# A change to a kernel

A Trainium2 kernel in Tile. Each change is traced through the code before it is run; then its result is given, and at the end why.

## The inputs

From the reference program:

~~~python
D_MODEL = 1024
BATCH = 1
SEQ = 512
DEPTH = 2
GRID_W = 64
CTX_LEN = 256
QBLOCK = 128
DIFF_HEADS = 4
DIFF_QK_DIM = 64
DIFF_V_DIM = 2 * DIFF_QK_DIM
DIFF_WIDTH = DIFF_HEADS * DIFF_V_DIM
S5_WIDTH = 512
S5_GROUP = 16
S5_GROUPS = S5_WIDTH // S5_GROUP
S5_STATE = 64
WIN_Q_HEADS = 8
WIN_KV_HEADS = 2
WIN_HEAD_DIM = 64
WIN_GROUP = WIN_Q_HEADS // WIN_KV_HEADS
WIN_WIDTH = WIN_Q_HEADS * WIN_HEAD_DIM
WINDOW = 128
ROPE_DIM = 64
N_BRANCHES = 3
D_FF = 4 * D_MODEL
ROPE_BASE = 10000.0
EPS = 1e-6
NEG_INF = -1e30
IN_WIDTHS = (2 * DIFF_HEADS * DIFF_QK_DIM, 2 * DIFF_HEADS * DIFF_QK_DIM, DIFF_WIDTH, S5_WIDTH,
             WIN_WIDTH, WIN_KV_HEADS * WIN_HEAD_DIM, WIN_KV_HEADS * WIN_HEAD_DIM, N_BRANCHES * D_MODEL)
D_IN = sum(IN_WIDTHS)
kernel_name = 'hybrid_diffattn_s5_swa_prefix_dit'
~~~

The reference program's inputs, by name, type and shape:

~~~text
x: float32 [1, 512, 1024]
c: float32 [1, 1024]
ctx: float32 [1, 256, 1024]
c_ctx: float32 [1024]
w_mod: float32 [2, 1024, 6144]
b_mod: float32 [2, 6144]
norm1_g: float32 [2, 1024]
norm2_g: float32 [2, 1024]
w_in: float32 [2, 1024, 5888]
diff_q_norm_g: float32 [2, 64]
diff_k_norm_g: float32 [2, 64]
diff_lam_q1: float32 [2, 64]
diff_lam_k1: float32 [2, 64]
diff_lam_q2: float32 [2, 64]
diff_lam_k2: float32 [2, 64]
diff_out_norm_g: float32 [2, 128]
s5_lambda_re: float32 [2, 2, 32, 64]
s5_lambda_im: float32 [2, 2, 32, 64]
s5_log_dt: float32 [2, 2, 32]
s5_b_re: float32 [2, 2, 32, 64, 16]
s5_b_im: float32 [2, 2, 32, 64, 16]
s5_c_re: float32 [2, 2, 32, 16, 64]
s5_c_im: float32 [2, 2, 32, 16, 64]
s5_d: float32 [2, 512]
s5_w_glu: float32 [2, 512, 512]
win_q_norm_g: float32 [2, 64]
win_k_norm_g: float32 [2, 64]
win_sink: float32 [2, 8]
w_proj_diff: float32 [2, 512, 1024]
w_proj_s5: float32 [2, 512, 1024]
w_proj_win: float32 [2, 512, 1024]
w_out: float32 [2, 1024, 1024]
w_ff1: float32 [2, 1024, 4096]
w_ff2: float32 [2, 4096, 1024]
~~~

## The kernel

This version passes the check below. Parts that the changes do not touch are left out, as marked.

~~~python
import math
from contextlib import ExitStack
import numpy as np
import concourse.bass as bass
import concourse.tile as tile
from concourse import mybir
FT = mybir.dt.float32
FR = mybir.dt.float32r
I32 = mybir.dt.int32
AF = mybir.ActivationFunctionType
OP = mybir.AluOpType
AX = mybir.AxisListType.X
PSUM = bass.MemoryType.PSUM
D = 1024
# ... lines 15 to 17 left out
T = NC_ + NL
# ... lines 19 to 25 left out
class Clk:
# ... lines 27 to 33 left out
        self.held = set()
# ... lines 35 to 57 left out
    def start(self, e, outs, ins, same=None):
        t = self.eng[e]
        same = same or e
# ... lines 61 to 108 left out
    def dma(self, e, o, i):
        t = self.start(e, [o], [i], "D")
# ... lines 111 to 114 left out
        for _, c in list(o.ap):
# ... lines 116 to 119 left out
        self.done("D", self.bw + 900.0, 0.0, [o], [i])
# ... lines 121 to 128 left out
    def fresh(self, tag, bufs, tile_ap):
        q = self.tags.setdefault(tag, [])
        if len(q) >= bufs:
# ... lines 132 to 134 left out
            for _, c in list(tile_ap.ap)[1:]:
# ... lines 136 to 142 left out
def _free(ap):
    n = 1
    for _, c in list(ap.ap)[1:]:
        n *= c
    return n
class Eng:
    def __init__(self, ck, e, real):
        self.ck, self.e, self.real = ck, e, real
    def __getattr__(self, name):
        f = getattr(self.real, name)
        def call(*args, **kw):
# ... lines 154 to 164 left out
            if self.e == "ACT":
                ptr = any(hasattr(kw.get(k), "ap") for k in ("scale", "bias"))
                c = (52.0 if any(a.space == PSUM for a in ins) else 93.0) + 0.833 * n + (93.0 if ptr else 0.0) + (93.0 if "accum_out" in kw else 0.0)
            elif self.e == "PO":
# ... lines 169 to 179 left out
class Prog:
# ... lines 181 to 188 left out
    def fire(self, name):
        self.events.add(name)
# ... lines 191 to 216 left out
def the_kernel(tc, A, out, dbg=None):
    nc = tc.nc
    P = Prog(tc, A, out, dbg)
    ck = P.ck
    V, S, PO, SY = (Eng(ck, e, r) for e, r in (("DVE", nc.vector), ("ACT", nc.scalar), ("PO", nc.gpsimd), ("SP", nc.sync)))
    fire = P.fire
    def rdy(*aps):
        return (ck.ready(*aps),)
    def rdp(*aps):
        return (ck.ready(*aps) + 300.0,)
    def idle(e, slack):
        return (ck.eng[e] - slack,)
    st = ExitStack()
    st.enter_context(tc.manual_schedule())
    cst = st.enter_context(tc.tile_pool(name="cst", bufs=1))
    cp_ = st.enter_context(tc.tile_pool(name="cp", bufs=30))
    wrp = st.enter_context(tc.tile_pool(name="wrp", bufs=10))
    wp = st.enter_context(tc.tile_pool(name="wp", bufs=2))
    gp_ = st.enter_context(tc.tile_pool(name="gp", bufs=6))
    xp_ = st.enter_context(tc.tile_pool(name="xp", bufs=6))
    op_ = st.enter_context(tc.tile_pool(name="op", bufs=3))
    mp_ = st.enter_context(tc.tile_pool(name="mp", bufs=2))
    sp = st.enter_context(tc.tile_pool(name="sp", bufs=8))
    ps = st.enter_context(tc.tile_pool(name="ps", bufs=2, space=PSUM))
    def new(pool, shape, dt, tag, name, bufs):
        t = pool.tile(shape, dt, tag=tag, name=name, bufs=bufs)
        ck.fresh(tag, bufs, t)
        return t
    def ct(name, dt=FT):
        return new(cp_, [128, 1024], dt, "C", name, 30)
    def gt_(n, name, dt=FT):
        return new(gp_, [128, 512], dt, "g", name, 6)[:, 0:n]
    def xt_(n, name, dt=FT):
        return new(xp_, [128, 776], dt, "x", name, 6)[:, 0:n]
    def ot_(n, name, dt=FT):
        return new(op_, [128, 512], dt, "o", name, 3)[:, 0:n]
    def small(n, name, dt=FT, th="g", bufs=4):
        return new(sp, [128, 8], dt, f"{th}_{name}", name, bufs)[:, 0:n]
    def pmm(name):
        return new(ps, [128, 512], FT, "mm", name, 2)
    def ptr(name):
        return new(ps, [128, 512], FT, "tr", name, 2)
    def psc(name):
        return new(ps, [128, 1024], FT, "sc", name, 2)
# ... lines 261 to 265 left out
        def matmul(o, lhsT, rhs, **kw):
            n = _free(rhs)
            if rhs.dtype == FR:
                c = max(103.0, 0.4233 * n)
            else:
                c = max(201.0, 1.676 * n) * (0.5 if 2 < o.ap[0][1] <= 64 else 1.0)
            r = nc.tensor.matmul(o, lhsT=lhsT, rhs=rhs, **kw)
            ck.op("PE", c, [o], [lhsT, rhs], 197.0, r)
            return r
        @staticmethod
        def transpose(o, i, idn):
            r = nc.tensor.transpose(o, i, idn)
            ck.op("PE", 109.0, [o], [i], 197.0, r)
            return r
    PE = TE
    def tt(e, o, a, b, op):
        return e.tensor_tensor(out=o, in0=a, in1=b, op=op)
    def stt(o, a, s, b, op0, op1):
        return V.scalar_tensor_tensor(o, a, s, b, op0=op0, op1=op1)
# ... lines 285 to 289 left out
    def act(o, a, f=AF.Copy, **kw):
        return S.activation(o, a, f, **kw)
    def put(dst, src):
        yield (rdy(src)[0] + 500.0,)
        SY.dma_start(dst, src)
    def slack(t0=[0.0]):
# ... lines 296 to 299 left out
    def rsqrt_steps(src, n, mul, w, out):
        x, a, b, y2, wi, y = [w[:, n * i:n * i + n] for i in range(6)]
        ts(x, src, mul, EPS, OP.mult, OP.add)
        yield rdy(x)
        wi, y = wi.bitcast(I32), y.bitcast(I32)
        V.tensor_scalar(wi, x.bitcast(I32), 1, None, op0=OP.arith_shift_right)
        yield rdy(wi)
        V.tensor_scalar(y, wi, -1.0, 1597463007.0, op0=OP.mult, op1=OP.add)
        y = y.bitcast(FT)
        for i in range(3):
            yield rdy(y)
            tt(V, a, y, y, OP.mult)
            yield rdy(a)
            stt(b, a, -0.5, x, OP.mult, OP.mult)
            yield rdy(b)
# ... lines 315 to 327 stand in the diff
    rope = cst.tile([128, 3, 4, 32], FT, name="rope")
    id16 = cst.tile([128, 16], FT, name="id16")
    sgn = cst.tile([128, 1], FT, name="sgn")
    ones = cst.tile([128, 1], FT, name="ones")
    gains = cst.tile([128, 4, 64], FT, name="gains")
    sink = cst.tile([128, 2, 8], FT, name="sink")
    nsink = cst.tile([128, 2, 8], FT, name="nsink")
    qss = cst.tile([128, 48], FT, name="qss")
# ... lines 336 to 347 left out
    def bcast_row(dst, src, n):
        SY.dma_start(dst, bass.AP(tensor=src.tensor, offset=src.offset, ap=[[0, 128], [1, n]]))
# ... lines 350 to 354 left out
    def vec_c(cst_):
        V.memset(sgn[0:64], 1.0)
        V.memset(sgn[64:128], -1.0)
        V.memset(ones, 1.0)
        pv = ptr("pvec2")
        PE.transpose(pv[:, 0:16], cst_[0:16], ident[0:16, 0:16])
        cw = cst.tile([128, 2, 16], FT, name="cw")
        act(cw[:, 0], pv[:, 0:16], AF.Tanh, scale=0.5)
        stt(cw[:, 1], cw[:, 0], 1.0, pv[:, 0:16], OP.add, OP.mult)
        ts(cv.rearrange("p k v -> p v k"), cw[:, 1].rearrange("p (v k) -> p v k", v=2), 0.5)
    def vec_l_loads():
# ... lines 366 to 372 left out
        PE.transpose(pv[:, 0:128], vst, ident)
        PE.transpose(pv[:, 128:130], vs2[0:2], ident[0:2, 0:2])
        V.tensor_copy(vecT, pv[:, 0:130])
    def vec_rest():
# ... lines 377 to 392 left out
        V.reduce_sum(lsum, lp[:, 0:256].rearrange("p (a d) -> p a d", d=64), axis=AX)
# ... lines 394 to 396 left out
        tt(V, neglam, lex[:, 2:4], lex[:, 0:2], OP.subtract)
# ... lines 398 to 410 left out
        def g(self, k, t0, n):
            if t0 >= NC_:
                return self.L[k // 2][:, k % 2, t0 - NC_:t0 - NC_ + n]
            return self.C[k // 4][:, k % 4, t0:t0 + n]
# ... lines 415 to 420 left out
        def g(self, k, t0, n):
            if t0 >= NC_:
                return self.L[k // 2][:, k % 2, t0 - NC_:t0 - NC_ + n]
            return self.C[:, k, t0:t0 + n]
# ... lines 425 to 446 left out
    def mod_start(ld, ahead):
        pm = [psc("pmod") for i in range(2)]
        ws = [next(ld) for i in range(ahead)]
        yield rdy(cv)
        for k in range(8):
            w = ws.pop(0)
            for i in range(2):
                yield rdy(w[i])
                for c in (0, 512):
                    PE.matmul(pm[i][0:2, c:c + 512], lhsT=cv[:, k], rhs=w[i][:, c:c + 512], start=k == 0, stop=k == 7)
# ... lines 457 to 462 left out
        yield rdy(pm[0])
        for c in (0, 512):
            for i in range(2):
                (act, V.tensor_copy)[i](row[i][0:2, c:c + 512], pm[i][0:2, c:c + 512])
        for c in (0, 4):
            for i in range(2):
                for m in range(c, c + 4):
                    PE.transpose(pt[:, 16 * i + 2 * m:16 * i + 2 * m + 2], row[i][0:2, 128 * m:128 * m + 128], ident[0:2, 0:2])
# ... lines 471 to 473 left out
        fire("mod00")
    def mod_thread(l, jobs, step):
        items = [(f0, vecs, k) for (f0, vecs) in jobs for k in range(8)]
        q = []
        def load(i):
            f0, vecs, k = items[i]
            w = new(mp_, [128, 256], FT, "mraw", "mraw", 3)
# ... lines 481 to 484 left out
        for i, (f0, vecs, k) in enumerate(items):
# ... lines 486 to 491 left out
            yield idle("PO", step)
            nv = 256 * len(vecs)
            if k == 0:
                acc = new(mp_, [128, 512], FT, "macc", "macc", 1)[:, 0:nv]
            t_ = acc if k == 0 else gt_(nv, "mtmp")
            for v in vecs:
                act(t_[:, 256 * v:256 * v + 256], w, scale=cv[:, k, v:v + 1])
            if k:
                tt(PO, acc, acc, t_, OP.add)
            if k == 7:
                yield (rdy(acc)[0] + 5000.0,)
                pm = ptr("pm")
                for i_ in range(nv // 128):
                    PE.transpose(pm[:, 128 * i_:128 * i_ + 128], acc[:, 128 * i_:128 * i_ + 128], ident)
                ms = small(4, "msum", bufs=1)[:, 0:nv // 128]
                V.reduce_sum(ms, pm[:, 0:nv].rearrange("p (a b) -> p a b", b=128), axis=AX)
# ... lines 508 to 511 left out
                if f0 == 1792:
                    fire(f"mod{l}a")
        fire(f"mod{l}")
    def norm_scale(l, which, vecs):
        p = 1 if which == 0 else 4
        for v in vecs:
            stt(nsc[:, l, which, :, v], mod[:, l, 8 * p:8 * p + 8, v], 1.0,
                ngain[:, l, which], OP.add, OP.mult)
    class Sq:
        def __init__(self, n):
            self.n, self.k, self.done = n, 0, 0
            P.cnt[2] += 1
            self.ev = f"sq{P.cnt[2]}"
            self.acc = gt_(n, "nacc")
        def add(self, x):
            P.spawn(1, self.adds(x))
        def adds(self, x):
            yield rdy(x)
            if self.k == 0:
                self.k = 1
                act(self.acc, x, AF.Square)
            else:
                sq = gt_(self.n, "nsq")
                act(sq, x, AF.Square)
                yield rdy(sq)
                tt(V, self.acc, self.acc, sq, OP.add)
            self.done += 1
            if self.done == 8:
                fire(self.ev)
    def norm(l, which, h, ahi, alo, t0, n, v, ev, sq):
        p = 0 if which == 0 else 3
        nt = n // 128
        yield sq.ev
# ... lines 545 to 556 stand in the diff
            stt(afs[k], h.g(k, t0, n), nsc[:, l, which, k, v:v + 1], rb[:, 0:n], OP.mult, OP.mult)
        first(0)
# ... lines 559 to 568 stand in the diff
        xn = Act("xn")
        for (t0, n, v, r, ev) in groups:
            rb = ptr("prb")
            for i in range(n // 128):
                PE.transpose(rb[:, 128 * i:128 * i + 128], r[:, i:i + 1].to_broadcast([128, 128]), ident)
            rbs = gt_(n, "nrb")
            act(rbs, rb[:, 0:n])
            for k in range(8):
                yield rdy(rbs)
                tt((V, PO)[k % 2], xn.g(k, t0, n), h.g(k, t0, n), rbs, OP.mult)
        yield "mod00"
        a = P.a1 = (Act("ah", FR), Act("al", FR))
        fire("a1")
        def first(k, t0, n, v):
            x = xn.g(k, t0, n)
            ts(x, x, nsc[:, 0, 0, k, v:v + 1], mod[:, 0, k, v:v + 1], OP.mult, OP.add)
            act(a[0].g(k, t0, n), x)
        for (t0, n, v, r, ev) in groups:
            first(0, t0, n, v)
            for k in range(8):
                yield 300.0
                if k < 7:
# ... lines 591 to 597 stand in the diff
    GEV = 1
    def plain(ap2, r0, k, c0, n):
        v = ap2[r0:r0 + 128 * k, c0:c0 + n].rearrange("(k p) n -> p k n", p=128)
        return (k, n, lambda a, hk: [(lambda rv: rv, v[:, a:a + hk])])
    def spec_wq(l, j):
        W = A["w_in"][l]
# ... lines 604 to 657 left out
    def w_issue():
# ... lines 659 to 663 left out
        raw = new(wrp, [128, 512], FT, "wraw", "wraw", 10)
        rv = raw.rearrange("p (k n) -> p k n", k=hk)
        for (dst, src) in srcs(qi * hk, hk):
            SY.dma_start(dst(rv), src)
# ... lines 668 to 671 left out
    class Wq:
        def __init__(self, k):
            self.hk, self.t = k // 4, []
        def __getitem__(self, ix):
            _, k, c = ix
            return self.t[k // self.hk][:, k % self.hk, c]
    subs = []
    def w_sub():
        while subs:
            a = subs.pop(0)
            tt(PO if ck.eng["PO"] + 600.0 < ck.eng["DVE"] else V, *a, OP.subtract)
    def w_split():
# ... lines 684 to 686 left out
        k, n, _ = specs[cur[2]]
        if cur[0] is None:
            cur[0] = (new(wp, [128, 2048], FR, "whi", "whi", 2), Wq(k))
            cur[1] = 0
        hi, lo = cur[0]
        raw = ring.pop(0)
        s = slice(512 * cur[1], 512 * cur[1] + 512)
        wlo = new(wrp, [128, 512], FR, "wraw", "wlo", 10)
        act(hi[:, s], raw)
        w_sub()
        subs.append((wlo, raw, hi[:, s].bitcast(FT)))
        lo.t.append(wlo.rearrange("p (k n) -> p k n", k=k // 4))
        cur[1] += 1
        if cur[1] == 4:
            ready_w.append((hi.rearrange("p (k n) -> p k n", k=k), lo))
# ... lines 702 to 707 left out
    def wpump(n=1):
        for _ in range(n):
            w_split()
    def pump(t0=[0.0]):
# ... lines 712 to 723 left out
    def mm_fm(po, w, wk, c0, a, ak, t0, n, evs=None):
        whi, wlo = w
        ahi, alo = a
        m = len(wk)
        for i in range(m):
            if evs:
                yield evs[i]
            for j, (x, y) in enumerate(((whi, ahi), (whi, alo), (wlo, ahi))):
                PE.matmul(po, lhsT=x[:, wk[i], c0:c0 + 128], rhs=y.g(ak[i], t0, n),
                          start=i == 0 and j == 0, stop=i == m - 1 and j == 2)
            if i < m - 1 and slack():
                pump()
                yield 0.0
    R8 = list(range(8))
# ... lines 738 to 748 left out
    def s5_params():
# ... lines 750 to 757 left out
        def rest():
            return idle("DVE", 300.0)
        def vexp(o, x, a, b, ki):
# ... lines 761 to 764 left out
            stt(b, a, -0.693145751953125, x, OP.mult, OP.add)
            stt(b, a, -1.42860682030941723212e-6, b, OP.mult, OP.add)
# ... lines 767 to 776 left out
        ki1 = gt_(1, "ki1", I32)
        yield from vexp(dte, dt, e1, e2, ki1)
        q = [pu[:, 128 + 64 * i:192 + 64 * i] for i in range(12)]
        ki = gt_(64, "ki", I32)
# ... lines 781 to 788 left out
        stt(r, a, -1.5703125, ang, OP.mult, OP.add)
        stt(r, a, -4.837512969970703125e-4, r, OP.mult, OP.add)
        stt(r, a, -7.549789948768648e-8, r, OP.mult, OP.add)
# ... lines 792 to 794 left out
        stt(a, b, -4.0, a, OP.mult, OP.add)
# ... lines 796 to 808 left out
        stt(ab, a, -1.0, a, OP.mult, OP.max)
# ... lines 810 to 903 left out
    def s5_tables(l):
# ... lines 905 to 983 left out
        def back(E, d, CA, GP):
# ... lines 985 to 995 left out
            for g in range(4):
                lo = 128 * g + (112 if d == 0 else 0)
# ... lines 998 to 1031 left out
    def s5_rot(l, lead):
        if l == 0:
            yield "n1l0"
        for E in range(8):
# ... lines 1036 to 1059 left out
            if E % 2:
                yield 3000.0
                fire(f"tc{l}_{E // 2}")
    def s5_main(l, need_ctx):
# ... lines 1064 to 1085 left out
        def stage_a(i):
# ... lines 1087 to 1090 left out
            PO.tensor_copy(z["ur"][:, :, 0:CCH], z["u"][:, :, CCH - 1::-1])
            PO.tensor_copy(z["ur"][:, :, CCH:NCH], z["u"][:, :, NCH - 1:CCH - 1:-1])
# ... lines 1093 to 1099 left out
        def stage_b(i):
# ... lines 1101 to 1115 left out
            tt(PO, t1, Z[:, :, 0:96], co[:, :, 0:96], OP.mult)
# ... lines 1117 to 1119 left out
            z["ss"] = ss = xb[:, 388:772].rearrange("p (g d c) -> p g d c", g=2, d=2)
            sz, s1 = [x_.rearrange("p (g d) c -> p g d c", g=2) for x_ in (sw, t1)]
            tt(V, ss[:, :, 0], s1[:, :, 0], sz[:, :, 0], OP.add)
            if need_ctx:
                tt(V, ss[:, :, 1, CCH - 1::-1], s1[:, :, 1, 0:CCH], sz[:, :, 1, 0:CCH], OP.add)
            tt(V, ss[:, :, 1, NCH - 1:CCH - 1:-1], s1[:, :, 1, CCH:NCH], sz[:, :, 1, CCH:NCH], OP.add)
        def stage_f(i):
            z = step[i]
            ue, Tt, H, ss = z["u"], z.pop("T"), z.pop("H"), z.pop("ss")
            z["py"] = py = z["ps"][:, 512:512 + n].rearrange("p (g c) -> p g c", g=2)
            for g in range(2):
                PE.matmul(py[:, g], lhsT=Tt[:, g], rhs=ue[:, g, c0:], start=True, stop=False)
                PE.matmul(py[:, g], lhsT=H[:, g, 0], rhs=ss[:, g, 0, c0:], start=False, stop=False)
                PE.matmul(py[:, g], lhsT=H[:, g, 1], rhs=ss[:, g, 1, c0:], start=False, stop=True)
        def stage_g(i):
# ... lines 1135 to 1139 left out
            stt(y2, y2, 1.0, y, OP.add, OP.mult)
        def stage_h(i):
# ... lines 1142 to 1145 left out
            stt(y, y2, 1.0, y, OP.add, OP.mult)
# ... lines 1147 to 1152 left out
        def steps(i):
# ... lines 1154 to 1161 left out
            yield rdp(z["ss"])
            fire(f"s5s{l}_{i}")
# ... lines 1164 to 1168 left out
            fire(f"s5e{l}_{i}")
            del step[i]
            left[Q] -= 1
            if left[Q] == 0:
                yield rdy(quart[Q][0])
                store(Q)
                fire(f"s5q{l}_{Q}")
        yield f"su{l}"
        for i in range(16):
            if i % 4 == 0:
                yield f"ta{l}_{i // 4}"
                yield f"tc{l}_{i // 4}"
                load_q(i // 4)
            if i > 1:
                yield f"s5e{l}_{i - 2}"
            load(i)
            P.spawn(3, steps(i))
        for Q in range(4):
            yield f"s5q{l}_{Q}"
        fire(f"s5{l}")
    def tm_group(w, a, t0):
        po = pmm("ptm")
        ahi, alo = a
        for i in range(2):
            for k in range(8):
                for j, (x, y) in enumerate(((ahi, w[0]), (alo, w[0]), (ahi, w[1]))):
# ... lines 1195 to 1204 left out
    def qk_evac(*args):
        ev = f"fin{P.fins}"
        P.fins += 1
        pend.append(ev)
        P.spawn(1, qk_steps(*args, ev))
    def qk_steps(po, l, gi, t0, dst, nh, split, j, ev):
# ... lines 1211 to 1213 left out
        sq = gt_(2 * n, "sq")
        keep(sq, po)
        act(sq.rearrange("p (t c) -> p t c", t=2), pv_, AF.Square)
        lat = t0 >= NC_
        tix = (t0 - NC_) // 128 if lat else 4
        if split:
            ss = small(2 * nh, "qks", bufs=2)
        else:
            ss = qss[:, 24 * j + 4 * tix:24 * j + 4 * tix + 8]
        yield rdy(sq)
        V.reduce_sum(ss, sq.rearrange("p (h d) -> p h d", d=64), axis=AX)
        qn = gt_(2 * n, "qn")
        tt(V, q4(qn), pv_.rearrange("p t (h d) -> p t h d", d=64),
           gains[:, gi].unsqueeze(1).unsqueeze(1).to_broadcast([128, 2, nh, 64]), OP.mult)
        keep(qn)
        free(po)
        fire(ev + "r")
        qr = qn
        if lat:
            qt = tix
            qsn = sq
            for hf in range(2):
                tt(PO, q4(qsn)[:, :, :, 32 * hf:32 * hf + 32], q4(qn)[:, :, :, 32 - 32 * hf:64 - 32 * hf],
                   rope[:, 1 + hf, qt:qt + 2].unsqueeze(2).to_broadcast([128, 2, nh, 32]), OP.mult)
            for hf in range(2):
                x_ = q4(qr)[:, :, :, 32 * hf:32 * hf + 32]
                tt(PO, x_, x_, rope[:, 0, qt:qt + 2].unsqueeze(2).to_broadcast([128, 2, nh, 32]), OP.mult)
        if split:
            rw = new(sp, [128, 48], FT, "g_rq", "rq", 2)[:, 0:12 * nh]
            rs = small(2 * nh, "rs", bufs=2)
            yield from rsqrt_steps(ss, 2 * nh, 1.0 / 64, rw, rs)
# ... lines 1245 to 1247 left out
        free(sq)
        if split:
            qh = qr.rearrange("p (h d) -> p h d", d=64)
            tt(V, qh, qh, rs.unsqueeze(2).to_broadcast([128, 2 * nh, 64]), OP.mult)
# ... lines 1252 to 1254 left out
        for b in range(nb):
            for i in range(2):
                PE.transpose(pt[:, 256 * b + 128 * i:256 * b + 128 * i + 128], qr[:, n * i + 128 * b:n * i + 128 * b + 128], ident)
        free(qn)
        if split:
# ... lines 1260 to 1262 left out
            for h in range(nh)[::-1]:
                k2 = dst(h)
                tt(V, k2[64:128], pt[64 * (h % 2):64 * (h % 2) + 64, 256 * (h // 2):256 * (h // 2) + 256],
                   k2[0:64].bitcast(FT), OP.subtract)
# ... lines 1267 to 1269 left out
        fire(ev)
    def gemm_in(l, a, need_ctx, kv_ev):
# ... lines 1272 to 1274 left out
        R = {}
        def do_su():
            for j in range(2):
                w = wnext()
                for (t0, n) in ((NC_, NL), (0, NC_)):
                    for m in range(2):
                        f0 = 256 * j + 128 * m
# ... lines 1282 to 1288 stand in the diff
                        act(sv, po.rearrange("p (c j) -> p j c", j=8))
                        P.spawn(1, put(su_d[l][f0:f0 + 128, :, t0 // 8:(t0 + n) // 8], sv))
                        pump()
                        yield 0.0
            yield 1200.0
            fire(f"su{l}")
        def do_qk(gi, dst, groups, split=False):
# ... lines 1296 to 1308 left out
        def q_norms(kind):
            w = gt_(288, "rqw")
            y = gt_(48, "rqy")
            nz = 48 if need_ctx else 40
            yield from rsqrt_steps(qss[:, 0:nz], nz, 1.0 / 64, w, y[:, 0:nz])
            for i in range(2):
                ts(qrs[:, kind, i, 0:nz], y[:, 0:nz], (0.125, -0.125)[i])
        def do_gates(j0, j1):
            for j in range(j0, j1):
                w = wnext()
                for m in range(2):
                    for (t0, n) in (((NC_, NL), (0, NC_)) if need_ctx else ((NC_, NL),)):
# ... lines 1321 to 1323 left out
                        yield from mm_fm(po, w, R8, 128 * m, a, R8, t0, n)
                        tgt = gt_(n, "tgt")
# ... lines 1326 to 1343 left out
        class VV:
            pass
# ... lines 1346 to 1351 left out
        if not need_ctx:
            V.memset(qss[:, 16:24], 1.0)
# ... lines 1354 to 1357 left out
        fire(f"diff_in{l}")
# ... lines 1359 to 1363 left out
        for t0 in AG:
# ... lines 1365 to 1376 left out
        fire(f"win_in{l}")
        yield from do_gates(NGATE[l], 12)
    def slot(tag, bufs):
        q = ck.tags.get(tag, [])
        return (min([ck.last(n) for n in q if n not in ck.held] or [0.0]) if len(q) >= bufs else 0.0,)
    def keep(*aps):
        ck.held.update(a.name for a in aps)
    def free(*aps):
        ck.held.difference_update(a.name for a in aps)
    class Unit:
        def drive(self):
            us = self.us
            for i, u in enumerate(us):
# ... lines 1390 to 1392 left out
                if i > 1:
                    yield us[i - 2].ev + "d"
                yield u.ev + "q"
                yield rdp(u.q2)
                for m in range(2):
                    if i:
                        yield us[i - 1].ev + f"e{m}"
                    yield slot("sc", 2)
                    s_ = u.qk(m)
                    keep(s_)
                    P.spawn(1, u.soft(m, s_))
                free(u.q2)
                if i + 2 < len(us):
                    P.spawn(1, us[i + 2].prep())
            for u in us[-2:]:
                yield u.ev + "d"
        def hi_lo(self, parts):
            for (hi, hi2, lo, lo2, q) in parts:
                act(hi, q)
                act(hi2, q)
            yield rdy(self.q2[:, 0])
            for (hi, hi2, lo, lo2, q) in parts:
                for o in (lo, lo2):
                    tt(PO, o, q, hi.bitcast(FT), OP.subtract)
            fire(self.ev + "q")
        def evac(self, pt, p, nb, name):
            for b0 in range(0, nb, 4):
# ... lines 1420 to 1422 left out
                for b in range(b0, b1):
                    PE.transpose(tr[:, 128 * (b - b0):128 * (b - b0) + 128], p[:, 128 * b:128 * b + 128], ident)
                (V.tensor_copy if b0 else act)(pt[:, 128 * b0:128 * b1], tr[:, 0:128 * (b1 - b0)])
    def diff_attn(l, need_ctx):
# ... lines 1427 to 1429 left out
        tiles = [(NC_ + 128 * i, T) for i in range(4)] + ([(0, NC_), (128, NC_)] if need_ctx else [])
        class U(Unit):
            us = []
            def __init__(self, t0, nk, hd, shared):
                self.t0, self.nk, self.hd, self.sh = t0, nk, hd, shared
                self.ev = f"da{l}_{len(self.us)}"
                tix = (t0 - NC_) // 128 if t0 >= NC_ else 4 + t0 // 128
                self.rs = [[qrs[:, 0, i, 24 * m + 4 * tix + hd:24 * m + 4 * tix + hd + 1] for i in range(2)] for m in range(2)]
                self.e = [None, None]
                self.us.append(self)
            def prep(self):
                self.sm = small(8, "sm", th="x")
                self.q2 = q2 = gt_(512, "q2", FR).rearrange("p (s m t) -> p s m t", s=2, m=2)
                keep(q2)
# ... lines 1444 to 1455 left out
            def soft(self, m, s_):
                sm, rs = self.sm, self.rs[m]
                yield rdy(s_)
                mx, nb = sm[:, 4 + m:5 + m], sm[:, 6 + m:7 + m]
                V.reduce_max(mx, s_, axis=AX)
                yield rdy(mx)
                tt(V, nb, mx, rs[1], OP.mult)
                yield rdy(nb)
                self.e[m] = e = xt_(self.nk, f"de{m}")
                act(e, s_, AF.Exp, scale=rs[0], bias=nb, accum_out=sm[:, m:m + 1])
                keep(e)
                free(s_)
                fire(self.ev + f"e{m}")
                if m == 0:
                    return
                yield self.ev + "e0"
# ... lines 1472 to 1475 left out
                stt(rho, sm[:, 0:1], rc[:, 1:2], neglam[:, l:l + 1], OP.mult, OP.mult)
                yield rdy(rho)
                p = self.e[0]
                stt(p, e, rho, p, OP.mult, OP.add)
                free(e)
                yield rdp(p)
                nb = self.nk // 128
                pt = xt_(self.nk, "dpt")
                keep(pt)
                yield from self.evac(pt, p, nb, "dtr")
                free(p)
                yield rdp(pt)
                yield slot("tr", 2)
                hd, sh = self.hd, self.sh
                if not sh:
                    sh.update(osb=ot_(512, "osb"), n=0)
                osb = sh["osb"]
# ... lines 1493 to 1500 left out
                free(pt)
                act(osb[:, 128 * hd:128 * hd + 128], o, scale=rc[:, 0:1])
                sh["n"] += 1
                fire(self.ev + "d")
                if sh["n"] == 4:
                    P.spawn(1, self.post(osb))
            def post(self, osb):
                sq = gt_(512, "dsq")
                act(sq, osb, AF.Square)
                yield rdy(sq)
                ss = small(8, "dss", th="x", bufs=2)
                ss, rs = ss[:, 0:4], ss[:, 4:8]
# ... lines 1513 to 1529 left out
        for (t0, nk) in tiles:
            sh = {}
# ... lines 1532 to 1534 left out
    def win_attn(l, need_ctx):
# ... lines 1536 to 1538 left out
        tiles = [(NC_ + 128 * i, i) for i in range(4)] + ([(0, None), (128, None)] if need_ctx else [])
        cnt = [0]
        class U(Unit):
# ... lines 1542 to 1572 left out
            def soft(self, v, s_):
# ... lines 1574 to 1583 left out
                V.reduce_max(mx, s_, axis=AX)
                yield rdy(mx)
                ts(nbias, mx, self.rs[v][1], nsink[:, l, hd:hd + 1], OP.mult, OP.min)
                yield rdy(nbias)
                e = xt_(self.nk, f"we{v}")
                act(e, s_, AF.Exp, scale=self.rs[v][0], bias=nbias, accum_out=sm[:, 0:1])
                keep(e)
                free(s_)
                act(sm[:, 1:2], sink[:, l, hd:hd + 1], AF.Exp, bias=nbias)
                fire(self.ev + f"e{v}")
# ... lines 1594 to 1600 left out
                pt = xt_(self.nk, f"wpt{v}")
                keep(pt)
                yield from self.evac(pt, e, nb + 2, "wtr")
                free(e)
                self.pt[v] = pt
                if v == 0:
                    fire(self.ev + "p")
                    return
                yield self.ev + "p"
                yield rdp(*self.pt)
                yield slot("tr", 2)
                sh = self.sh
                if not sh:
                    sh.update(yt=ot_(512, "wyo"), n=0)
                yt = sh["yt"]
# ... lines 1616 to 1621 left out
                free(*self.pt)
                act(yt[:, 128 * self.g_:128 * self.g_ + 128], o)
                sh["n"] += 1
                fire(self.ev + "d")
                if sh["n"] == 4:
                    P.spawn(1, self.post(yt))
            def post(self, yt):
                yield from put(yw_d[l][:, :, self.t0:self.t0 + 128], yt.rearrange("p (h t) -> p h t", h=4))
                cnt[0] += 1
                if cnt[0] == len(tiles):
                    fire(f"yw{l}")
        for (t0, qi) in tiles:
            sh = {}
            for g in range(4):
                u = U(t0, qi, g, sh)
        yield from u.drive()
    def y_thread(l, src, ctx, ev, done, wait=()):
        for w_ in wait:
            yield w_
        yield ev
        yr = Act4("yr", FT, ctx)
        groups = ((NC_, NL), (0, NC_)) if ctx else ((NC_, NL),)
        for (t0, n) in groups:
            for k in (0, 2):
                SY.dma_start(yr.two(k, t0, n), src[:, k:k + 2, t0:t0 + n])
        yh, yl = Act4("yh", FR, ctx), Act4("yl", FR, ctx)
        for (t0, n) in groups:
            for k in range(4):
                yield rdy(yr.g(k, t0, n))
                act(yh.g(k, t0, n), yr.g(k, t0, n))
                tt(V, yl.g(k, t0, n), yr.g(k, t0, n), yh.g(k, t0, n).bitcast(FT), OP.subtract)
        P.ys[done] = (yh, yl)
        fire(done)
    def glu(l, need_ctx):
        evs = []
        def glu_out(th, v, ph, pl, ev):
            yield rdy(th)
            stt(th, th, 1.0, v, OP.add, OP.mult)
            xv = th.rearrange("p (j c) -> p j c", j=8)
            ph = ph.rearrange("p (c j) -> p j c", j=8)
            pl = pl.rearrange("p (c j) -> p j c", j=8)
            yield rdy(th)
            act(ph, xv, scale=0.25)
            yield rdy(ph)
            stt(pl, xv, 0.25, ph.bitcast(FT), OP.mult, OP.subtract)
            fire(ev)
        src = ys_d[l]
# ... lines 1669 to 1671 left out
        for (t0, n) in groups:
# ... lines 1673 to 1675 left out
            for k in range(4):
                SY.dma_start(gr.g(k, t0, n).rearrange("p (j c) -> p j c", j=8),
                             src[128 * k:128 * k + 128, :, t0 // 8:(t0 + n) // 8])
            for k in range(4):
                yield rdy(gr.g(k, t0, n))
                act(gh.g(k, t0, n), gr.g(k, t0, n))
                tt(V, gl.g(k, t0, n), gr.g(k, t0, n), gh.g(k, t0, n).bitcast(FT), OP.subtract)
            for m in range(4):
                v = gr.g(m, t0, n)
                pz = pmm("pz")[:, 0:n]
                yield from mm_fm(pz, w, R4, 128 * m, (gh, gl), R4, t0, n)
                if len(evs) > 1:
                    yield evs[-2]
                th = gt_(n, "glu_t")
                act(th, pz, AF.Tanh, scale=0.25)
                evs.append(f"glu{l}_{len(evs)}")
                P.spawn(1, glu_out(th, v, yh.g(m, t0, n), yl.g(m, t0, n), evs[-1]))
                pump()
                yield 0.0
        for e in evs:
            yield e
        P.ys[l] = (yh, yl)
    def merge(l, need_ctx):
# ... lines 1699 to 1702 left out
        def tload():
            if pos[0] < len(items):
                br, mo, t0, n = items[pos[0]]
                tg = gt_(n, "tgl")
# ... lines 1707 to 1712 left out
        def fin(ma, hi, lo):
            yield rdy(ma)
            act(hi, ma, scale=0.5)
            yield rdy(hi)
            stt(lo, ma, 0.5, hi.bitcast(FT), OP.mult, OP.subtract)
            left[0] -= 1
            if left[0] == 0:
                fire(f"mrg{l}")
        tload()
        tload()
        for b in range(3):
# ... lines 1724 to 1734 left out
            for ch in range(2):
                w = wnext()
                for mi in range(4):
                    mo = 4 * ch + mi
                    for (t0, n) in groups:
                        tg = tgs.pop(0)
                        po = pmm("pp")[:, 0:n]
                        yield from mm_fm(po, w, R4, 128 * mi, y, R4, t0, n)
                        ma = macc.g(mo, t0, n)
                        if b == 0:
                            stt(ma, tg, 1.0, po, OP.add, OP.mult)
                        else:
                            stt(tg, tg, 1.0, po, OP.add, OP.mult)
                            tt(PO if b == 1 else V, ma, ma, tg, OP.add)
# ... lines 1749 to 1755 left out
    def upd(h, mo, t0, n, po, l, part, v, old=None):
        stt(h.g(mo, t0, n), po, mod[:, l, 8 * part + mo, v:v + 1], h.g(mo, t0, n) if old is None else old, OP.mult, OP.add)
# ... lines 1758 to 1761 left out
    def ffn(l, h, f, groups, evs, after):
        hid = {}
        def ff1(j, first):
# ... lines 1765 to 1770 left out
                def g(self, k, t0, n):
                    if t0 >= NC_:
                        return hl[self.s][:, k, t0 - NC_:t0 - NC_ + n]
                    return hc[:, k, self.s, t0:t0 + n]
            hi, lo = HH(0), HH(1)
            hid[j] = (hi, lo)
            gr = [(t0, n, ev) for (t0, n, v), ev in zip(groups, evs)]
            if not first and l == 1:
# ... lines 1779 to 1788 stand in the diff
                act(hi.g(i, t0, n), r)
                tt(V, lo.g(i, t0, n), r, hi.g(i, t0, n).bitcast(FT), OP.subtract)
                pump()
                yield 0.0
        def ff2(e, last):
            class HH:
                def __init__(self, s):
                    self.s = s
                def g(self, k, t0, n):
                    return hid[2 * e + k // 2][self.s].g(k % 2, t0, n)
            a = (HH(0), HH(1))
            full = groups if l == 0 else [(NC_, NL, 0)]
            for gi, gr in enumerate([(g_,) for g_ in groups] if last else [full]):
                sq = Sq(gr[0][1]) if last and l == 0 else None
                PUMP[0] = 900.0 if last and gr[0][1] < NL else 1900.0
                for ch in range(2):
                    w = wnext()
                    for mi in range(4):
                        for (t0, n, v) in gr:
                            po = fps("pf2", t0 == 0, n)
                            yield from mm_fm(po, w, R4, 128 * mi, a, R4, t0, n)
                            upd(h, 4 * ch + mi, t0, n, po, l, 5, v)
                            if sq:
                                sq.add(h.g(4 * ch + mi, t0, n))
                            pump()
                            yield 0.0
                if last:
                    after(gi, sq)
        yield from ff1(0, True)
        yield from ff1(1, False)
        for e in range(8):
            if e < 7:
                yield from ff1(2 * e + 2, False)
            yield from ff2(e, e == 7)
            if e < 7:
                yield from ff1(2 * e + 3, False)
    def out_tokens(h, t0, n):
        for i in range(n // 128):
            for k0 in range(0, 8, 4):
                pt = ptr("pout")
                for k in range(4):
                    PE.transpose(pt[:, 128 * k:128 * k + 128], h.g(k0 + k, t0 + 128 * i, 128), ident)
                o = gt_(512, "oo")
# ... lines 1832 to 1837 left out
    def main():
        xs = []
        s5 = s5_thread()
        next(s5)
        cst_ = vec_c_loads()
        ld = start_loads(xs)
        P.spawn(6, mod_start(ld, 4))
        P.spawn(4, s5)
        yield rdy(cst_)
        vec_c(cst_)
        h = Act("h0")
        ss0 = small(6, "ss0", bufs=1)
        def stats(x, i):
            sqj = ct("sqj")
            act(sqj, x, AF.Square, accum_out=ss0[:, i:i + 1])
        def norm0():
            yield rdy(ss0)
            rw = new(sp, [128, 48], FT, "g_rq", "rq", 2)
            rs = small(6, "rs", bufs=2)
            yield from rsqrt_steps(ss0, 6, 1.0 / D, rw, rs)
            yield from norm_first(h, rs)
        for i in range(6):
            x = xs[i]
            yield rdy(x)
            for c in (0, 4):
                pt = ptr("pxt")
                for k in range(4):
                    PE.transpose(pt[:, 128 * k:128 * k + 128], x[:, 128 * (c + k):128 * (c + k) + 128], ident)
# ... lines 1866 to 1883 left out
        for l in range(2):
            need_ctx = l == 0
            a = P.a1
            for i in range(4):
                if l == 0 and i < 2:
                    SY.dma_start(h_d[l][:, 4 * i:4 * i + 4, 0:NC_], h.C[i])
                SY.dma_start(h_d[l][:, 2 * i:2 * i + 2, NC_:T], h.L[i])
# ... lines 1891 to 1898 stand in the diff
            yield f"mod{l}"
            m = P.m[l]
            groups = [(NC_, NL, 0), (0, NC_, 1)] if need_ctx else [(256, 256, 0), (512, 256, 0)]
            evs = [f"n2_{l}_{i}" for i in range(2)]
            norm_scale(l, 1, (0, 1) if need_ctx else (0,))
            h = f = None
            olds = []
            oitems = [(mo, t0, n) for (t0, n, v) in groups for mo in range(8)]
# ... lines 1907 to 1913 stand in the diff
            oload()
            for gi, (t0, n, v) in enumerate(groups):
                sq = Sq(n)
                PUMP[0] = 1900.0 if n == NL else 900.0
                for j in range(4):
                    w = wnext()
                    for i in range(2):
# ... lines 1921 to 1923 left out
                        yield from mm_fm(po, w, R8, 128 * i, m, R8, t0, n)
                        upd(h, 2 * j + i, t0, n, po, l, 2, v, olds.pop(0))
                        sq.add(h.g(2 * j + i, t0, n))
# ... lines 1927 to 1931 left out
                P.spawn(0, norm(l, 1, h, f[0], f[1], t0, n, v, evs[gi], sq))
                pump()
                yield 0.0
            if l == 0:
                def after(gi, sq):
                    if gi == 0:
                        P.a1 = (Act("a1h", FR), Act("a1l", FR))
                    t0, n, v = groups[gi]
                    def nrm():
                        yield "mod1a"
                        if gi == 0:
                            norm_scale(1, 0, (0, 1))
                        yield from norm(1, 0, h, P.a1[0], P.a1[1], t0, n, v, ("n1l1", "n1c1")[gi], sq)
                    P.spawn(0, nrm())
                P.spawn(2, mod_thread(1, [(256 * i, (0, 1)) for i in range(8)] + [(2048 + 256 * i, (0,)) for i in range(16)], 1000.0))
                fire("ffn0")
            else:
                def after(gi, sq):
                    t0, n, v = groups[gi]
                    P.spawn(0, out_tokens(h, t0, n))
            PUMP[0] = 1900.0
            yield from ffn(l, h, f, groups, evs, after)
            PUMP[0] = 1900.0
            f = None
    def Act4x(s, need_ctx, l):
# ... lines 1957 to 1962 left out
    def s5_thread():
# ... lines 1964 to 1966 left out
        yield "ffn0"
# ... lines 1968 to 1991 left out
_INS = ['x', 'c', 'ctx', 'c_ctx', 'w_mod', 'b_mod', 'norm1_g', 'norm2_g', 'w_in',
# ... lines 1993 to 1996 left out
def kernel(**inputs):
# ... lines 1998 to 2001 left out
    src = {n: np.ascontiguousarray(inputs[n]) for n in _INS}
    src.update(_consts())
    for name, a in src.items():
        arrays[f"in_{name}_dram"] = a
        aps[name] = nc.dram_tensor(f"in_{name}_dram", a.shape, mybir.dt.from_np(a.dtype), kind="ExternalInput").ap()
# ... lines 2007 to 2011 left out
~~~

## The check

Each version is built for the chip and then run in the instruction-level simulator with its race detector on. The run must end, and the outputs must be finite and agree with the reference within bounds. A version can fail by a data race, a semaphore race, a deadlock, NaN or inf, wrong values, a read of memory that it has not written, or a refusal by the build. The simulator fills memory that was never written with NaN and refuses most reads of bytes that still belong to an earlier tile. Tile gives a tile its slot at its first write; tiles of one tag take their slots in the order in which the code first writes them, while other ready work may be reordered; a deadlock over slots is found when the kernel is built.

## Change 1, to the kernel above

~~~diff
--- before.py
+++ after.py
@@ -315,13 +315,6 @@
             o = out if i == 2 else (y2 if i == 0 else wi.bitcast(FT))
             stt(o, b, 1.5, y, OP.add, OP.mult)
             y = o
-    def rsqrt(src, n, mul, th):
-        m = 8 if th == "g" else 4
-        w = new(sp, [128, 6 * m], FT, f"{th}_rq", "rq", 1)[:, 0:6 * n]
-        o = small(n, "rs", th=th, bufs=2)
-        for _ in rsqrt_steps(src, n, mul, w, o):
-            pass
-        return o
     ident = cst.tile([128, 128], FT, name="ident")
     SY.dma_start(ident, A["k_ident"])
     masks = cst.tile([128, 2, 128], FT, name="masks")
@@ -545,12 +538,17 @@
         yield rdy(sq.acc)
         pm = ptr("pnm")
         for i in range(nt):
-            PE.matmul(pm[:, i:i + 1], lhsT=sq.acc[:, 128 * i:128 * i + 128], rhs=ones, start=True, stop=True)
-        rs = rsqrt(pm[:, 0:nt], nt, 1.0 / D, "n")
+            PE.transpose(pm[:, 128 * i:128 * i + 128], sq.acc[:, 128 * i:128 * i + 128], ident)
+        w = new(sp, [128, 32], FT, "n_rq", "rq", 1)
+        ss, rs = w[:, 24:24 + nt], w[:, 28:28 + nt]
+        V.reduce_sum(ss, pm[:, 0:n].rearrange("p (a b) -> p a b", b=128), axis=AX)
+        yield rdy(ss)
+        yield from rsqrt_steps(ss, nt, 1.0 / D, w[:, 0:6 * nt], rs)
         yield rdy(rs)
         rb = ptr("prb")
         for i in range(nt):
             PE.transpose(rb[:, 128 * i:128 * i + 128], rs[:, i:i + 1].to_broadcast([128, 128]), ident)
+        keep(rb)
         afs = []
         def first(k):
             afs.append(gt_(n, "naf"))
@@ -559,10 +557,19 @@
         for k in range(8):
             if k < 7:
                 first(k + 1)
+            if k == 6:
+                free(rb)
             sh = mod[:, l, 8 * p + k, v:v + 1]
-            hi, lo = ahi.g(k, t0, n), alo.g(k, t0, n)
-            act(hi, afs[k], AF.Identity, bias=sh)
-            stt(lo, afs[k], sh, hi.bitcast(FT), OP.add, OP.subtract)
+            hi, lo, af = ahi.g(k, t0, n), alo.g(k, t0, n), afs[k]
+            if k % 2 == 0:
+                act(hi, af, AF.Identity, bias=sh)
+                stt(lo, af, sh, hi.bitcast(FT), OP.add, OP.subtract)
+            else:
+                act(af, af, AF.Identity, bias=sh)
+                act(hi, af)
+                tt(PO, lo, af, hi.bitcast(FT), OP.subtract)
+            fire(f"{ev}_{k}")
+            yield idle("DVE", 700.0)
         fire(ev)
     def norm_first(h, rs):
         groups = ((NC_, NL, 0, rs[:, 0:4], "n1l0"), (0, NC_, 1, rs[:, 4:6], "n1c0"))
@@ -591,7 +598,7 @@
                     first(k + 1, t0, n, v)
                 tt((V, PO)[k % 2], a[1].g(k, t0, n), xn.g(k, t0, n), a[0].g(k, t0, n).bitcast(FT), OP.subtract)
                 if t0:
-                    fire(f"n1k{k}")
+                    fire(f"{ev}_{k}")
             fire(ev)
     specs = []
     NGATE = (8, 5)
@@ -1282,7 +1289,7 @@
                         if t0 == 0:
                             yield from kv_ev()
                         po = pmm("psu")[:, 0:n]
-                        evs = [f"n1k{k}" for k in range(8)] if l == j == m == 0 and t0 else None
+                        evs = [f"n1l{l}_{k}" for k in range(8)] if j == m == 0 and t0 else None
                         yield from mm_fm(po, w, R8, 128 * m, a, R8, t0, n, evs)
                         sut = gt_(n, "sut")
                         sv = sut.rearrange("p (j c) -> p j c", j=8)
@@ -1779,10 +1786,8 @@
                 gr = [(NC_, NL, None)]
             order = [(i, g_) for g_ in gr for i in range(2)] if first else [(i, g_) for i in range(2) for g_ in gr]
             for i, (t0, n, ev) in order:
-                if first and ev and i == 0:
-                    yield ev
                 po = fps("pf1", t0 == 0, n)
-                yield from mm_fm(po, w, R8, 128 * i, f, R8, t0, n)
+                yield from mm_fm(po, w, R8, 128 * i, f, R8, t0, n, [f"{ev}_{k}" for k in range(8)] if first and i == 0 else None)
                 r = gt_(n, "fr")
                 act(r, po, AF.Relu)
                 tt(V, r, r, r, OP.mult)
@@ -1891,8 +1896,6 @@
             load_gains(l)
             def kv_ev():
                 yield f"n1c{l}"
-            if l:
-                yield f"n1l{l}"
             yield from gemm_in(l, a, need_ctx, kv_ev)
             del a
             yield from merge(l, need_ctx)
@@ -1907,7 +1910,7 @@
             def oload():
                 if oitems:
                     mo, t0, n = oitems.pop(0)
-                    old = gt_(n, "hold")
+                    old = xt_(n, "hold")
                     SY.dma_start(old, h_d[l][:, mo, t0:t0 + n])
                     olds.append(old)
             oload()
~~~

### Trace

1. The hunks in order.
- Hunk 1 removes the helper `rsqrt`, with its tiles of tags `n_rq` and `n_rs`.
- Hunk 2 replaces the ones-matmul in `norm` by transposes into `pm` (tag `tr`, 2 slots) and a `reduce_sum`. One `n_rq` tile of [128, 32] holds scratch, `ss` and `rs`. The steps of `rsqrt_steps` now yield.
- Hunk 3 adds `free(rb)` (its `keep(rb)` is in hunk 2), an odd-k path through ScalarE and GpSimd, events `{ev}_{k}` and a yield in every trip.
- Hunks 4 and 5 rename `n1k{k}` and extend the per-k waits to layer 1.
- Hunk 6 makes `ff1` wait per k.
- Hunk 7 drops `yield f"n1l{l}"`.
- Hunk 8 moves `hold` from tag `g` to tag `x`.

2. Layout of `w`. For n = 512, nt = 4: scratch is columns 0:24, `ss` 24:28, `rs` 28:32. For n = 256: scratch 0:12, `ss` 24:26, `rs` 28:30. The ranges are disjoint. In `rsqrt_steps`, `x` is written from `ss`, then `wi`, `y`, `a`, `b`. Trip 0 writes `y2`, trip 1 writes `wi`, trip 2 writes `out`. Each read follows a write.

3. The sum. `sq.acc` is [feature, token]. A 128-column transpose gives [token, feature], and `reduce_sum` over b = 128 gives the sum per token, as the matmul with `ones` did. It reads `pm[:, 0:n]`, exactly the nt blocks written, 2 KiB at most, one bank. It has one PSUM input.

4. The odd path. `act(af, af, AF.Identity, bias=sh)` shifts in place, `act(hi, af)` rounds, and `tt(PO, lo, af, hi.bitcast(FT), OP.subtract)` takes the remainder. All operands are in SBUF, so GpSimd touches no PSUM. `hi` and `lo` get the same values as on the even path.

5. Events. `norm_first` fires `n1l0_0..7`, which `do_su` awaits for l = 0. `norm` fires `n1l1_k` and `n2_l_i_k`. In `ff1(0, True)` both groups carry a real `ev`, since `None` appears only under `not first`. Every awaited name is fired by a printed line.

6. The dropped wait. `a = P.a1` is set in `after(0, sq)` inside `ffn`, before layer 1 begins. `do_su` takes `(NC_, NL)` first, and matmul i waits on `n1l1_i`. The context group waits on `n1c1`. Whether `do_su` is the first reader of `a` lies in lines that are left out.

7. Life of `rb`. It is written before the loop and last read by `first(7)` in trip k = 6. Before the change no yield stood in the printed loop. Now six yields of `idle("DVE", 700.0)` lie between the write and the last read. Tag `tr` has two slots. Can another thread need the slot of `rb` while its readers sit later in a queue? Tile releases `rb` only after its last reader, so a reuse cannot race, but it can wait. `keep` only feeds `slot(...)`, and `norm` calls `ptr("pnm")` and `ptr("prb")` without `slot("tr", 2)`.

8. A single outside user. In layer 0, `mod_thread(1, ...)` takes `ptr("pm")` once per eight items, and its reader `reduce_sum` follows at once. With `rb` in one slot it cycles through the other. No cycle comes from this user alone.

9. Two norms, layer 0, norm 2. Group 0 has n = 512. Its norm runs while main does the eight `mm_fm` chains of group 1 (n = 256). Each chain has 24 matmuls at max(103, 0.4233·256) = 108 ns, so 2.6 µs a chain and about 21 µs in all. Norm 0 needs the last square, the sum, about thirteen dependent small VectorE steps, the transposes, and seven trips of roughly 1.3 to 2 µs. That totals near 20 µs, so an overlap with norm 1 is possible.

10. Layer 1, norm 2, groups (256, 256) and (512, 256). The window is the same 21 µs, and the trips of norm 0 are half as long. An overlap there is less likely.

11. Between layers. `after(0, sq)` spawns the latent norm, and `after(1, sq)` spawns the context norm after 8 chains of 12 matmuls at 108 ns, 96 × 108 ≈ 10.4 µs. The latent norm (n = 512) needs several microseconds before `rb` exists, then holds it through trips k = 0..6. VectorE also carries `upd` and the `Sq` adds in that window. So the context norm reaches `ptr("pnm")` while `rb` of the latent norm is live.

12. Slots in that overlap. Latent `pm` is slot X and latent `rb` is slot Y. Context `pm` takes X, already read. Context `rb` comes after its own rsqrt chain, and context `pm` is released by its `reduce_sum`, so X is free again. Tile allocates from a free pool, so two live `rb` tiles fit. Both slots are then held until one norm ends. A third user in that window could be `mod_thread`, which may be finished, a left-out user of `tr`, or `qk_steps`, whose transposes come after `do_su`. The readers of each `rb` are VectorE `stt` instructions that do not depend on `do_su`. This correction narrows step 7: the overlap alone closes no cycle.

13. Tag `n_rq`, one slot. Context `w` is first written by its `reduce_sum`. Latent `w` is last read by the `prb` transposes, some microseconds after spawn. If the context sum were issued inside the latent chain, VectorE would wait on a release behind itself. The latent chain starts about 10 µs earlier and takes about half of that. Both norms wait on `"mod1a"`; it fires after 8 of 24 jobs, well before the end of `ffn`. The margin holds.

14. Tag `g`, six slots. `afs[k+1]` now lives across one yield, two norms hold up to two such tiles each, and `sq.acc` of the next group lives across the whole group. Main adds `nsq`, `fr` or `sut`, and `sut` is read by a delayed `put`. Counting only the tiles named here, at the layer boundary: latent `naf` 2, context `nacc` 1, `nsq` 1 to 2, up to five of six. Later: `naf` 2 + 2 and `sut` 1 to 2, up to six. Moving `hold` to `x` frees two slots in norm 2, where `x` has no attention users. If slots go round in order, an `nacc` that outlives six newer `g` tiles blocks. The latent norm now creates eight `naf` tiles while context `nacc` is live. The passing loop also created eight there, so strict rotation is not what the builder demands.

15. Weighing. No printed line gives a wrong value, an unwritten read or an illegal operand. The possible fault is a slot deadlock on `tr` or `g` from the new yields, and it is not certain on any traced schedule. The riskiest access is the late read of `rb` in `first(7)`. It closes because `V.reduce_sum(ss, pm[:, 0:n]...)` frees the other slot at once. The forecast is a narrow pass.

Verdict before the run: it passes the check (chance of passing: 57 in 100).

### Result

The version deadlocked.

~~~text
DeadlockException: Deadlock detected!
Tile rq_19041 (needed by I-19042, InstTensorReduce from kernel.py::154) is waiting for a slot of tag 'n_rq' of pool 'sp' (bufs=1); all of that tag's slots are held by rq_18888.
If the tiles on a line above must be live at the same time, raise bufs= for their tag or give some of them another tag.
  line 2011, in kernel: with tile.TileContext(nc) as tc:
~~~

## Trying a fix

Step 13 names this fault but trusts its margin: `n_rq` has one slot, `rq_19041` waits in a later norm's `V.reduce_sum` (I-19042), and `rq_18888` is held by the earlier norm, whose steps now yield. The patch enforces an order: each norm waits for the previous norm's event.

~~~diff
--- before.py
+++ after.py
@@ -532,5 +532,8 @@
             if self.done == 8:
                 fire(self.ev)
-    def norm(l, which, h, ahi, alo, t0, n, v, ev, sq):
+    def norm(l, which, h, ahi, alo, t0, n, v, ev, sq, prev=[]):
+        before = prev[:]
+        prev[:] = [ev]
+        yield from before
         p = 0 if which == 0 else 3
         nt = n // 128
~~~

Every use of one norm's `w` and `rb` is now issued before the next norm takes either, so neither the `n_rq` slot nor the two `tr` slots are contested between norms, and no space is added. A norm waits only on one that started earlier, so no cycle of events arises. The next `nacc` lives longer in tag `g`, and left-out users of `tr` or `g` may still meet a live `rb` or `naf`. Chance of passing: 70 in 100.

The patched version passed the check.

The run confirms that ordering the norms removes the deadlock; the patched version was not run on a chip. The patch cures the fault but adds more order than needed: a norm waits for the whole previous norm, including the eight trips that no longer use `w`. It gives up the overlap of two norms. An event fired after the `prb` transposes, or a second `n_rq` slot, would be other places to mend; neither was tested.

## Why change 1 failed

By the check's rule a tile takes its slot at its first write, and the slot returns only after the tile's last access. The kernel runs under `tc.manual_schedule()`, in which each engine issues its instructions in the order in which the kernel wrote them, so a sum that waits for a slot holds back the VectorE steps of the earlier norm behind it. The last readers of that norm's `w`, the `prb` transposes, depend on those steps. Before the change, `for _ in rsqrt_steps(...)` with `pass` wrote the whole chain without a yield. Now the chain yields while `w` is live, so another norm's sum can be written in the middle of it.

On a chip. The build stops while the instructions are being ordered, so no program exists and nothing reaches a chip.

The trace in hindsight. Step 13 set the right condition and then dismissed it: "The latent chain starts about 10 µs earlier and takes about half of that ... The margin holds." The 10.4 µs is counted correctly. The half was a guess at engine time, while the order in which the threads write instructions decides the case.

The life of `w` holds 13 yields: `rdy(ss)`, eleven in `rsqrt_steps`, and `rdy(rs)`. Between the two `after` calls `ff2` has only eight unconditional `yield 0.0`; those in `mm_fm` depend on `slack()`. The lines that choose which thread resumes are left out, so these counts show that an overlap is possible, not that it fell there. That `"mod1a"` fires "well before the end of `ffn`" was also unchecked. The message does not say which two norms met, so the layer boundary is only the likely place.

Step 15 left `n_rq` out of the ranking and named `tr` and `g` instead. The patched version passes with the `rb` and `naf` lines unchanged, but it keeps the norms apart, so it does not test step 12's claim about two live `rb` tiles. In step 7, "`keep` only feeds `slot(...)`" goes beyond the printed lines.

To carry over. When a change puts yields inside the life of a tile, check whether more threads can hold such a tile at once than its tag has slots, and if so look for a wait that keeps their lives apart. An estimated margin of time does not close the question.
